# A change to a kernel

A Trainium2 kernel in raw Bass. Each change is traced through the code before it is run; then its result is given, and at the end why.

## The inputs

From the reference program:

~~~python
D_MODEL = 1024
BATCH = 1
SEQ = 256
DEPTH = 2
GRID_W = 64
CTX_LEN = 256
D_MIX = D_MODEL
CONF_W = D_MIX // 4
SCONV_W = D_MIX // 4
LRU_W = D_MIX // 2
MIX_HEAD_DIM = 64
MIX_HEADS = D_MIX // MIX_HEAD_DIM
CONF_K = 31
SCONV_K = 3
LRU_CONV_K = 4
CONF_PAD = ((CONF_K - 1) // 2, (CONF_K - 1) // 2)
SCONV_PAD = ((SCONV_K - 1) // 2, (SCONV_K - 1) // 2)
LRU_PAD = (LRU_CONV_K // 2, LRU_CONV_K - 1 - LRU_CONV_K // 2)
LRU_HEAD_DIM = 64
LRU_HEADS = LRU_W // LRU_HEAD_DIM
LRU_C = 8.0
D_FF = ((8 * D_MODEL // 3 + 127) // 128) * 128
N_EXPERTS = 8
TOP_K = 2
N_DENSE = (DEPTH + 1) // 2
N_MOE = DEPTH // 2
EPS = 1e-6
SPLITS = (CONF_W, 2 * CONF_W, 2 * CONF_W + SCONV_W, 2 * CONF_W + 2 * SCONV_W,
          2 * CONF_W + 3 * SCONV_W, 2 * CONF_W + 3 * SCONV_W + LRU_W)
W_IN_COLS = 2 * CONF_W + 3 * SCONV_W + 2 * LRU_W
C_X_START = SPLITS[4]
C_X_END = SPLITS[5]
kernel_name = 'hybrid_conformer_shortconv_rglru_moe_dit'
~~~

The reference program's inputs, by name, type and shape:

~~~text
x: float32 [1, 256, 1024]
c: float32 [1, 1024]
ctx: float32 [1, 256, 1024]
c_ctx: float32 [1024]
w_mod: float32 [2, 1024, 6144]
b_mod: float32 [2, 6144]
g_norm1: float32 [2, 1024]
g_norm2: float32 [2, 1024]
w_in: float32 [2, 1024, 2304]
conf_w: float32 [2, 31, 256]
conf_b: float32 [2, 256]
conf_ln_g: float32 [2, 256]
conf_ln_b: float32 [2, 256]
sconv_w: float32 [2, 3, 256]
lru_conv_w: float32 [2, 4, 512]
lru_conv_b: float32 [2, 512]
lru_wa: float32 [2, 2, 8, 64, 64]
lru_ba: float32 [2, 2, 512]
lru_wx: float32 [2, 2, 8, 64, 64]
lru_bx: float32 [2, 2, 512]
lru_lam: float32 [2, 2, 512]
g_mix: float32 [2, 1024]
w_out: float32 [2, 1024, 1024]
ffn_w1: float32 [1, 1024, 2816]
ffn_w3: float32 [1, 1024, 2816]
ffn_w2: float32 [1, 2816, 1024]
router_w: float32 [1, 1024, 8]
router_b: float32 [1, 8]
moe_w1: float32 [1, 8, 1024, 2816]
moe_w3: float32 [1, 8, 1024, 2816]
moe_w2: float32 [1, 8, 2816, 1024]
g_final: float32 [1024]
~~~

## The kernel

This version passes the check below. Parts that the changes do not touch are left out, as marked.

~~~python
import concourse.bass as bass
from concourse import mybir
from contextlib import ExitStack
F32 = mybir.dt.float32
F32R = mybir.dt.float32r
I32 = mybir.dt.int32
U32 = mybir.dt.uint32
ALU = mybir.AluOpType
ACT = mybir.ActivationFunctionType
AXX = mybir.AxisListType.X
P = 128
D = 1024
KD = D // P
NC = 256
NX = 256
T = NC + NX
# ... lines 17 to 19 left out
KF = DFF // P
# ... lines 21 to 34 left out
HEADS = D // 64
# ... lines 36 to 40 left out
SPL = 3
WIN_ORDER = [0, 1, 4, 3, 2, 5, 6, 7, 8]
NWIN, NWOUT = 9, 4
UP, DOWN = 2 * KF // 2, KF // 2
PER_EXPERT = UP + DOWN
GROUPS = 4
MOD_W = 32
MOD_K = 4
START_MODS = [(0, 0), (0, 1)]
MIX_MODS = {0: ([(0, 2), (0, 3)], [(0, 4), (0, 5)]), 1: ([(1, 2), (1, 3)], [(1, 4), (1, 5)])}
NORM_MODS = [(1, 0), (1, 1)]
RING = 3
E_SLOT = [j % RING for j in range(PER_EXPERT)]
# ... lines 54 to 84 left out
    for name, rows in parts:
# ... lines 86 to 89 left out
TABLES, COLS = [], 0
# ... lines 91 to 113 left out
            self.marks[name] = self.n
        return 1
SPLIT = [("w_in", 0, c) for c in WIN_ORDER] + [("w_out", 0, c) for c in range(NWOUT)]
for _g in range(2):
# ... lines 118 to 123 stand in the diff
    if c == ("w_out", 0, NWOUT - 1):
        return [(l, q, kq) for l, q in NORM_MODS for kq in range(MOD_K)]
    return []
def schedule():
    chunks = [("mod", l, q, kq) for l, q in START_MODS for kq in range(MOD_K)] + SPLIT[:SPL]
    for n, c in enumerate(SPLIT):
        chunks += SPLIT[n + SPL:n + SPL + 1]
        chunks += [("mod",) + m for m in mods_after(c)]
# ... lines 132 to 136 left out
def program(nc, a, out, known, marks):
    def at(*name):
        return known[name] if known else 1
    ctx = ExitStack()
    with ctx:
# ... lines 142 to 151 left out
        ident = sb("ident", [P, P])
        ones_d = sb("ones_d", [P, P])
        ones_h = sb("ones_h", [P, KD, HEADS])
        eps = sb("eps", [P, 1])
        idle = sb("idle", [P, 1])
# ... lines 157 to 173 left out
        sq = sb("sq", [P, 2, T])
        hid_s = nc.alloc_sbuf_tensor_at("hid_s", [P, 512], F32, offset=cursor[0])
        lt = nc.alloc_sbuf_tensor_at("lt", [P, 4, 16], F32, offset=cursor[0])
        rs = sb("rs", [P, T])
        area = cursor[0]
        h_hi = sb("h_hi", [P, KD, T], F32R)
# ... lines 180 to 211 left out
        y_hi = sb("y_hi", [P, D], F32R)
        y_lo = sb("y_lo", [P, D], F32R)
# ... lines 214 to 252 left out
        before = sb("before", [P, P])
# ... lines 254 to 271 left out
        bank = [ctx.enter_context(nc.psum_tensor(f"bank{i}", [P, 512], F32)) for i in range(8)]
        MOD, STAT = bank[6], bank[7]
        pe_done, act_done, dve_done, pool_done = sem("pe_done"), sem("act_done"), sem("dve_done"), sem("pool_done")
# ... lines 275 to 290 left out
        def free_name(c):
            return ("lo", ORD[c]) if c in ORD else ("used",) + c
        def free_sem(c):
            return dve_done if c in ORD else pe_done
        lo = [0, NC]
        streams = [(0, 1), (1,)]
        def tok(s):
            return slice(s * NC, (s + 1) * NC)
# ... lines 299 to 304 stand in the diff
            v = vp[:, t, NC + 2 * CONF_PAD:].rearrange("p (r w) -> p r w", r=ROWS)
            return v[:, :, k:k + GRID]
        def padded_v(t, s, k):
# ... lines 308 to 313 left out
        def weights(c):
# ... lines 315 to 320 left out
            if c[0] == "w_out":
                return a["w_out"][l].rearrange("(k p) c -> p k c", p=P)[:, :, 256 * c[2]:256 * c[2] + 256]
            if c[0] == "down":
                w = a["ffn_w2"][0].rearrange("(k p) c -> p k c", p=P)
                return w[:, KG * l:KG * l + KG, P * c[2]:P * c[2] + P]
            raise ValueError(c)
        pe_n, act_n, dve_n, pool_n = (Count(marks) for _ in range(4))
        fpe_n, fact_n, fdve_n = (Count(marks) for _ in range(3))
# ... lines 329 to 334 stand in the diff
                       (1, 0): (6, 1), (1, 1): (7, 0), (1, 2): (4, 0), (1, 3): (4, 1), (1, 4): (5, 0),
                       (1, 5): (5, 1)}[l, q]
            return bank[b][:, 256 * half:256 * half + 256]
        def mod_slot(l, q):
            return (6 * l + q) % 2
        def evacuated(c):
            if c[0] == "w_in" and c[2] != 3:
                return act_done, at("evac", ORD[c])
# ... lines 343 to 357 left out
        def y_low(i8, l, ts, dve, V):
            dve.wait_ge(act_done, at("y_hi", l, i8))
            V.scalar_tensor_tensor(h_lo[:, i8, ts], y[:, i8, ts], colv("g_mix", 8 * l + i8),
                                   h_hi[:, i8, ts].bitcast(F32), ALU.mult, ALU.subtract)\
                .then_inc(dve_done, dve_n("y_lo", l, i8))
        block = ctx.enter_context(nc.Block())
        @block.sync
        def _(sp):
            def load(c):
# ... lines 367 to 370 left out
                if c[0] == "up":
                    dst = slot.rearrange("p (k w c) -> p k w c", k=KD, w=2)
                    f = P * (KG * c[1] + c[2])
                    for w, name in enumerate(("ffn_w1", "ffn_w3")):
                        src = a[name][0].rearrange("(k p) c -> p k c", p=P)[:, :, f:f + P]
                        sp.dma_start(dst[:, :, w, :], src).then_inc(raw_in[n % RAW], 16)
                else:
                    k = {"mod": 2, "down": KG}.get(c[0], KD)
                    dst = slot[:, 0:width(c)].rearrange("p (k c) -> p k c", k=k)
                    sp.dma_start(dst, weights(c)).then_inc(raw_in[n % RAW], 16)
            def gate_weights(l):
                for w, name in enumerate(("lru_wa", "lru_wx")):
                    for d in range(2):
                        src = a[name][l, d].rearrange("(t u) i j -> u i t j", u=2)
# ... lines 385 to 391 left out
            first = MOD_K * len(START_MODS)
# ... lines 393 to 401 left out
            def expert_chunk(e, j, slot, landed):
                if j < UP:
                    m, k0, nk, c0, nc_ = UPC[j]
                    src = a[("moe_w1", "moe_w3")[m]][0].rearrange("e (k p) c -> (e k) p c", p=P)
                    src = src[bass.ds(e * KD + k0, nk), :, c0:c0 + nc_]
                    sp.dma_start(slot.rearrange("p (k c) -> p k c", k=nk), src.rearrange("k p c -> p k c"))\
                      .then_inc(landed[E_SLOT[j]], 16)
                else:
                    src = a["moe_w2"][0].rearrange("e (k p) c -> (e k) p c", p=P)
                    src = src[bass.ds(e * KF + 2 * (j - UP), 2), :, :]
# ... lines 412 to 414 left out
            last = {E_SLOT[j]: j for j in range(PER_EXPERT)}
# ... lines 416 to 559 left out
        def _(pe):
            def mm(dst, lhsT, rhs, first, last):
                return nc.tensor.matmul(dst, lhsT, rhs, start=first, stop=last)
# ... lines 563 to 566 left out
            def tables(n):
                _, rows, _ = TABLES[n]
# ... lines 569 to 582 left out
            def columns(l, q):
                pe.wait_ge(dve_done, at("mod_row", l, q))
                if (l, q) == START_MODS[0]:
                    pe.wait_ge(pool_done, at("fold"))
                for t in range(2):
                    o = 96 * l + 16 * q + 8 * t
                    i = mm(MOD[:, o:o + 8], mrow[:, mod_slot(l, q), P * t:P * t + P], fold[:, :], True, True)
                i.then_inc(pe_done, pe_n("mod_col", l, q))
            def modulation(l, q):
                rows = mod_rows(l, q)
                for kq in range(MOD_K):
                    c = ("mod", l, q, kq)
                    slot = POS[c] % RAW
                    pe.wait_ge(raw_in[slot], arrived[c])
                    for kk in range(2):
                        for g in range(GROUPS):
                            o = D * kk + 256 * g
                            i = mm(rows[MOD_W * g:MOD_W * g + MOD_W, :], cc[:, 2 * kq + kk, :], raw[:, slot, o:o + 256],
                                   kq == kk == 0, kq == MOD_K - 1 and kk == 1)
                    i.then_inc(pe_done, pe_n("used", *c))
            def mean_square(l, w, ts, blocks):
                for d in blocks:
                    pe.wait_ge(act_done, at("sq", l, w, d))
                    for g in range(GROUPS):
                        tokens, cols = quarter(ts, g)
                        i = mm(STAT[32 * g:32 * g + 32, cols], ones_d[:, 0:32], sq[:, d % 2, tokens], d == 0, d == KD - 1)
                    i.then_inc(pe_done, pe_n("ms", l, w, d))
            def broadcast(dst, ts, done, count, *name):
                for g in range(GROUPS):
                    tokens, cols = quarter(ts, g)
                    i = mm(dst[:, tokens], ident[:, 32 * g:32 * g + 1].to_broadcast([P, P]), rs[:, cols], True, True)
                i.then_inc(done, count(*name))
            def inverse_root(l, w, ts):
                pe.wait_ge(dve_done, at("r", l, w))
                broadcast(STAT, ts, pe_done, pe_n, "rs", l, w)
            def take(c):
                s = ORD[c]
                pe.wait_ge(dve_done, at("lo", s))
# ... lines 621 to 636 stand in the diff
                    pe.wait_ge(act_done, at("cc"))
                    pe.wait_ge(dve_done, at("xT", "in", KD - 1))
                    modulation(*START_MODS[0])
                    pe.wait_ge(dve_done, at("PT_early"))
                    mean_square(l, 1, slice(0, T), range(KD))
                    inverse_root(l, 1, slice(0, T))
                    modulation(*START_MODS[1])
# ... lines 644 to 648 left out
                for n, c in enumerate(WIN_ORDER):
                    project(("w_in", l, c), slice(0, T) if c in (5, 6) else ts, ("h_lo", l, 1) if n == 0 else None)
                    if l == n == 0:
                        pe.wait_ge(table_in, 16 * sum(len(parts) for parts, _, _ in TABLES[1:]))
# ... lines 653 to 655 left out
                        i.then_inc(pe_done, pe_n("tables"))
                pe.wait_ge(gate_in, 8 * 16 * (l + 1))
                for q in range(8):
# ... lines 659 to 663 left out
                    else:
                        pe.wait_ge(act_done, at("gate_read", l, q - 2))
                    for w in range(2):
                        i = mm(bank[2 * (q % 2) + w][:, :], G[:, 8 * d + 4 * w + t, :], xc[:, t, :], True, True)
                    i.then_inc(pe_done, pe_n("gate", l, q))
                    if q == 3:
# ... lines 670 to 721 stand in the diff
                inverse_root(l, 2, ts)
                if l == 1:
                    break
                for g in range(2):
                    for i11 in range(KG):
# ... lines 727 to 735 left out
                        i.then_inc(pe_done, pe_n("mm", ORD[c]))
# ... lines 737 to 777 left out
            def gather(name, part, b):
                src = (ht_hi, ht_lo)[part]
# ... lines 780 to 784 left out
            def back(d0, done, count, name, x=False, s=False):
                for d in range(d0, d0 + 4):
                    dst = bank[BACK[d // 2]][:, 256 * (d % 2):256 * (d % 2) + 256]
# ... lines 788 to 823 left out
            def turn_bank_free(j, de, ae, sd, sa, top, s):
# ... lines 825 to 828 left out
                _, kind, n = max(u for u in users if u[0] < j)
# ... lines 830 to 904 left out
            def expert(turn_no, top=False, s=True):
# ... lines 906 to 936 left out
                def down(j):
# ... lines 938 to 943 left out
                    for kk in range(2):
                        k = 2 * (j - UP) + kk
                        for half in range(2):
                            cols = slice(D * kk + 512 * half, D * kk + 512 * half + 512)
# ... lines 948 to 1027 left out
            for d in range(KD):
                pe.wait_ge(fin_dve, at("fin_sq", d))
                for g in range(GROUPS):
                    tokens, cols = quarter(slice(0, NX), g)
# ... lines 1032 to 1042 left out
        def _(act):
            def hi(s):
                if s >= len(SPLIT):
                    return
                c = SPLIT[s]
                n = width(c)
                act.wait_ge(raw_in[POS[c] % RAW], arrived[c])
                if s >= SPL:
                    act.wait_ge(pe_done, at("mm", s - SPL))
                nc.scalar.activation(w_hi[:, s % SPL, 0:n], raw[:, POS[c] % RAW, 0:n], ACT.Copy)\
                    .then_inc(act_done, act_n("hi", s))
            def squares(l, w, ts, ready, blocks):
                for d in blocks:
                    act.wait_ge(dve_done, at("xT", *ready, d))
                    if d >= 2:
                        act.wait_ge(pe_done, at("ms", l, w, d - 2))
                    nc.scalar.activation(sq[:, d % 2, ts], xT[:, d, ts], ACT.Square)\
                        .then_inc(act_done, act_n("sq", l, w, d))
            def root(l, w, ts):
                act.wait_ge(pe_done, at("ms", l, w, KD - 1))
                _, cols = quarter(ts, 0)
                nc.scalar.activation(rs[:, cols], STAT[:, cols], ACT.Sqrt, bias=eps[:, :])\
                    .then_inc(act_done, act_n("sd", l, w))
            def h_high(l, w, which, dst, name):
                for d in range(KD):
                    act.wait_ge(dve_done, at("t", l, w, d))
                    for s in which:
                        shift = modT[:, l, 8 * (0 if w == 1 else 3) + d, s:s + 1]
                        ap = dst[:, d, tok(s)] if name == "h_hi" else dst[:, d, :]
                        i = nc.scalar.activation(ap, tb[:, d % 2, tok(s)], ACT.Identity, bias=shift)
                        if s != which[-1]:
                            i.then_inc(act_done, act_n())
# ... lines 1075 to 1080 stand in the diff
                    dims = " ".join(f"a{i}" for i in range(len(src.shape)))
                    flat = src.rearrange(f"{dims} -> ({dims})") if len(src.shape) > 1 else src
                    act.dma_start(rows_sb[row:row + rows, n, :], flat.rearrange("(r c) -> r c", c=P))\
                       .then_inc(table_in if n else early_in, 16)
            act.wait_ge(dve_done, at("PT_early"))
            act.wait_ge(pool_done, at("cc_zero"))
# ... lines 1087 to 1095 stand in the diff
                squares(l, 1, slice(0, T), ("in",) if l == 0 else ("down", 1), range(KD) if l == 0 else [KD - 1])
                root(l, 1, slice(0, T))
                if l == 0:
                    hi(0)
                h_high(l, 1, (0, 1), h_hi, "h_hi")
                for n, c in enumerate(WIN_ORDER):
                    s = ORD[("w_in", l, c)]
                    b = bank[2 * (s % 3):2 * (s % 3) + 2]
                    if (l, n) == (0, 1):
                        act.wait_ge(dve_done, at("lam_abs"))
                        nc.scalar.activation(lt[:, 0, :], lt[:, 0, :], ACT.Exp, scale=-1.0)\
                            .then_inc(act_done, act_n("lam_exp"))
                    act.wait_ge(pe_done, at("mm", s))
                    hi(s + SPL)
                    for t in range(2):
                        last = ("evac", s) if t else ()
# ... lines 1112 to 1131 left out
                        i.then_inc(act_done, act_n(*last))
                def gates(d, t):
# ... lines 1134 to 1137 left out
                    else:
                        act.wait_ge(pe_done, at("mm", ORD[("w_in", l, WIN_ORDER[-1])]))
                    b = bank[2 * (q % 2):2 * (q % 2) + 2]
                    nc.scalar.activation(lr[:, t, :], b[0][:, :], ACT.Tanh, scale=0.5,
                                         bias=colv("lru_ba", 8 * l + q)).then_inc(act_done, act_n())
                    nc.scalar.activation(li[:, t, :], b[1][:, :], ACT.Tanh, scale=0.5,
                                         bias=colv("lru_bx", 8 * l + q)).then_inc(act_done, act_n("gate_read", l, q))
                    act.wait_ge(act_done, act_n.n - 1)
                    k = 8 * l + q
                    nc.scalar.activation(la[:, t, :], lr[:, t, :], ACT.Exp, scale=cln[:, k:k + 1],
                                         bias=cln[:, k:k + 1]).then_inc(act_done, act_n())
                    nc.scalar.activation(lr[:, t, :], lr[:, t, :], ACT.Tanh, scale=clp[:, k:k + 1],
# ... lines 1150 to 1159 stand in the diff
                            .then_inc(act_done, act_n("mult", l, 4 * d + t))
# ... lines 1161 to 1199 stand in the diff
                    break
                h_high(l, 2, (0, 1), h_hi, "h_hi")
                for g in range(2):
                    for i11 in range(KG):
                        s = ORD[("up", g, i11)]
# ... lines 1205 to 1207 left out
                        nc.scalar.activation(tb[:, i11 % 2, :], bank[2 * (s % 3)][:, :], ACT.Silu)\
                            .then_inc(act_done, act_n("silu", g, i11))
                        act.wait_ge(dve_done, at("hid", g, i11))
                        nc.scalar.activation(f_hi[:, i11, :], sq[:, i11 % 2, :], ACT.Copy)\
                            .then_inc(act_done, act_n("f_hi", g, i11))
                        hi(s + SPL)
# ... lines 1214 to 1224 stand in the diff
                for half in range(2):
                    nc.scalar.activation(ht_hi[:, t, 512 * half:512 * half + 512], bank[2 * t + half][:, :], ACT.Copy)\
                        .then_inc(act_done, act_n("ht_hi", t, half))
            act.wait_ge(dve_done, at("gap"))
            nc.scalar.activation(pr[:, :, 1], pr[:, :, 0], ACT.Exp).then_inc(act_done, act_n("gap_exp"))
            Kp, Kd, Ka = (at("per_expert", x) for x in ("pe", "dve", "act"))
            def e_hi(j, shift, level, name):
                act.wait_ge(exp_in[E_SLOT[j]], e_arrived[j] + level)
                if name != "first_hi":
                    act.wait_ge(pe_done, at("e_mm", (j - SPL) % PER_EXPERT) + shift)
                nc.scalar.activation(w_hi[:, j % SPL, :], raw[:, E_SLOT[j], :], ACT.Copy)\
                    .then_inc(act_done, act_n(name, j))
            def gathered(shift, which, part, name, b):
                act.wait_ge(pe_done, at(which, part) + shift)
                dst = (hc_hi, hc_lo)[part]
                for half in range(2):
                    nc.scalar.activation(dst[:, 4 * half:4 * half + 4, :],
                                         bank[b + half][:, :].rearrange("p (k c) -> p k c", c=CAP), ACT.Copy)\
                        .then_inc(act_done, act_n(*(((name if part else name + "_hi"),) if half else ())))
# ... lines 1244 to 1282 left out
            def expert(turn_no, top=False, s=True):
# ... lines 1284 to 1292 left out
                for j in range(PER_EXPERT):
                    n = j + SPL
                    act.wait_ge(pe_done, at("e_mm", j) + pp)
                    if j == PER_EXPERT - 1:
                        act.wait_ge(dve_done, at("e_slot_w") + de)
                        for half in range(2):
                            nc.scalar.activation(y_hi[:, 512 * half:512 * half + 512], bank[2 + half][:, :], ACT.Copy,
                                                 scale=slot_w[:, :]).then_inc(act_done, act_n("e_y_hi", half))
# ... lines 1301 to 1342 left out
            _, cols = quarter(slice(0, NX), 0)
# ... lines 1344 to 1350 left out
        def _(dve):
# ... lines 1352 to 1354 left out
            def low(s):
                if s >= len(SPLIT):
                    return
                n = width(SPLIT[s])
                dve.wait_ge(act_done, at("hi", s))
                V.tensor_tensor(w_lo[:, s % SPL, 0:n], raw[:, POS[SPLIT[s]] % RAW, 0:n],
                                w_hi[:, s % SPL, 0:n].bitcast(F32), ALU.subtract).then_inc(dve_done, dve_n("lo", s))
            def inverse_rms(l, w):
                ts = slice(lo[l] if w == 2 else 0, T)
                dve.wait_ge(act_done, at("sd", l, w))
                _, cols = quarter(ts, 0)
                V.reciprocal(rs[:, cols], rs[:, cols]).then_inc(dve_done, dve_n("r", l, w))
            def normed(l, w, which, low_part):
                def t_of(d):
                    if d >= 2:
                        dve.wait_ge(act_done, at("h_hi", l, w, d - 2) if low_part else at("h", d - 2))
# ... lines 1371 to 1376 left out
                def lo_of(d):
                    dve.wait_ge(act_done, at("h_hi", l, w, d))
# ... lines 1379 to 1384 left out
                dve.wait_ge(pe_done, at("rs", l, w))
                t_of(0)
                for d in range(KD):
                    if d + 1 < KD:
                        t_of(d + 1)
                    if (l, w, d) == (0, 1, 0):
                        low(0)
                    if low_part:
# ... lines 1393 to 1398 stand in the diff
                    dve.wait_ge(pe_done, at("mod_col", (i - 2) // 6, (i - 2) % 6))
                dve.wait_ge(pe_done, at("used", "mod", l, q, MOD_K - 1))
                V.tensor_copy(mrow[:, mod_slot(l, q), :], mod_rows(l, q)).then_inc(dve_done, dve_n("mod_row", l, q))
# ... lines 1402 to 1416 left out
            def to_columns(n):
                _, rows, col = TABLES[n]
# ... lines 1419 to 1449 left out
            def halved():
# ... lines 1451 to 1455 left out
                for name, n in (("conf_w", 124), ("lru_ba", 16), ("lru_bx", 16)):
                    V.tensor_scalar(colv(name, 0, n), colv(name, 0, n), 0.5, None, ALU.mult).then_inc(dve_done, dve_n())
# ... lines 1458 to 1462 left out
            for l in range(2):
# ... lines 1464 to 1470 left out
                def conf_taps(n):
                    for k in [next(taps, None) for _ in range(n)]:
                        if k is None:
                            return
                        for t in range(2):
                            w = colv("conf_w", 62 * l + 2 * k + t)
                            for s in st:
                                out_v, in_v = grid(y[:, t, tok(s)], s), padded_v(t, s, k)
                                own(2 * len(st) - 1)
                                if k == 0:
                                    i = V.tensor_scalar(out_v, in_v, w, colv("conf_b", 2 * l + t), ALU.mult, ALU.add)
# ... lines 1482 to 1487 stand in the diff
                    b = bank[2 * (s0 % 3):2 * (s0 % 3) + 2]
                    dve.wait_ge(pe_done, at("mm", s0))
                    low(s0 + SPL)
# ... lines 1491 to 1499 left out
                    if c == 1:
                        dve.wait_ge(pool_done, at("padded", l))
                        dve.wait_ge(act_done, at("evac", s0))
                        for t in range(2):
                            for s in st:
                                V.scalar_tensor_tensor(padded_v(t, s, CONF_PAD) if s else vp[:, t, CONF_PAD:CONF_PAD + NC],
                                                       grid(sq[:, t, tok(s)], s), 1.0, grid(tb[:, t, tok(s)], s),
                                                       ALU.add, ALU.mult).then_inc(dve_done, dve_n())
# ... lines 1508 to 1511 left out
                    elif c == 3:
                        dve.wait_ge(act_done, at("evac", ORD[("w_in", l, 4)]))
# ... lines 1514 to 1520 left out
                    elif c == 5:
# ... lines 1522 to 1533 left out
                        dve.wait_ge(act_done, at("evac", ORD[("w_in", l, 2)]))
                        V.tensor_tensor(y[:, 2:4, ts], y[:, 2:4, ts], sx[:, :, ts], ALU.mult)\
                            .then_inc(dve_done, dve_n("sx_read", l))
                    elif c == 6:
                        dve.wait_ge(act_done, at("evac", s0))
# ... lines 1539 to 1550 left out
                for d in range(2):
                    for t in range(4):
                        q = 4 * d + t
                        dve.wait_ge(act_done, at("a2", l, q))
                        V.scalar_tensor_tensor(lm[:, t, :], lm[:, t, :], 1.0, lr[:, t, :], ALU.add, ALU.mult)\
                            .then_inc(dve_done, dve_n())
                        V.scalar_tensor_tensor(li[:, t, :], li[:, t, :], 1.0, xc[:, t, :], ALU.add, ALU.mult)\
                            .then_inc(dve_done, dve_n())
                        own(1)
                        V.tensor_scalar(lm[:, t, :], lm[:, t, :], 0.0, None, ALU.max)\
# ... lines 1561 to 1584 stand in the diff
                                                 li[:, t, tok(s)][:, ::-1], lr[:, t, 0:1] if s else 0.0,
                                                 ALU.mult, ALU.add).then_inc(dve_done, dve_n())
                            own()
                        V.tensor_tensor(y[:, 4 + t, ts], y[:, 4 + t, ts], lr[:, t, ts], ALU.add)\
                            .then_inc(dve_done, dve_n())
                        own()
                        g_v = cxp[:, t, lo[l] // NC:2, 2:2 + 256]
                        y_v = y[:, 4 + t, ts].rearrange("p (s w) -> p s w", w=256)
                        if t == 0:
# ... lines 1594 to 1614 stand in the diff
                amplitude(l, 2)
                for c in range(NWOUT):
                    s0 = ORD[("w_out", l, c)]
                    dve.wait_ge(pe_done, at("mm", s0))
                    for t in range(2):
                        d = 2 * c + t
                        for s in st:
                            i = V.scalar_tensor_tensor(xT[:, d, tok(s)], bank[2 * (s0 % 3) + t][:, tok(s)],
# ... lines 1623 to 1629 stand in the diff
                inverse_rms(0, 2)
                normed(0, 2, (0, 1), True)
                for g in range(2):
                    for i11 in range(KG):
                        s0 = ORD[("up", g, i11)]
# ... lines 1635 to 1643 left out
                        if (g, i11) == (0, 0):
                            for m in NORM_MODS:
                                mod_row(*m)
                    for d in range(KD):
                        s0 = ORD[("down", g, d)]
                        dve.wait_ge(pe_done, at("mm", s0))
                        for s in range(2):
                            i = V.scalar_tensor_tensor(xT[:, d, tok(s)], bank[2 * (s0 % 3)][:, tok(s)],
# ... lines 1652 to 1658 stand in the diff
            dve.wait_ge(pe_done, at("logits"))
            V.tensor_copy(lg[:, :, :], MOD[:, LOGIT:LOGIT + 2 * NE].rearrange("p (t e) -> p t e", t=2))\
                .then_inc(dve_done, dve_n())
            own()
# ... lines 1663 to 1676 left out
            V.tensor_tensor(mask[:, :, :], oh[:, 0, :, :], oh[:, 1, :, :], ALU.add).then_inc(dve_done, dve_n("mask"))
            dve.wait_ge(act_done, at("gap_exp"))
            V.tensor_scalar(pr[:, :, 2], pr[:, :, 1], 1.0, None, ALU.add).then_inc(dve_done, dve_n())
            own()
            V.reciprocal(pr[:, :, 2], pr[:, :, 2]).then_inc(dve_done, dve_n())
# ... lines 1682 to 1711 left out
            for t in range(2):
                for half in range(2):
                    cols = slice(512 * half, 512 * half + 512)
# ... lines 1715 to 1930 left out
~~~

## The check

Each version is built for the chip and then run in the instruction-level simulator with its race detector on. The run must end, and the outputs must be finite and agree with the reference within bounds. A version can fail by a data race, a semaphore race, a deadlock, NaN or inf, wrong values, a read of memory that it has not written, or a refusal by the build. The simulator fills memory that was never written with NaN and refuses most reads of bytes that still belong to an earlier tile.

## Change 1, to the kernel above

~~~diff
--- before.py
+++ after.py
@@ -118,6 +118,8 @@
     SPLIT += [("up", _g, i) for i in range(KG)] + [("down", _g, d) for d in range(KD)]
 SPLIT += [("w_in", 1, c) for c in WIN_ORDER] + [("w_out", 1, c) for c in range(NWOUT)]
 ORD = {c: n for n, c in enumerate(SPLIT)}
+NORM_SPLIT = {(0, 2): ORD[("w_out", 0, NWOUT - 1)], (1, 1): ORD[("down", 1, KD - 1)]}
+LATE_SPLIT = set(NORM_SPLIT.values())
 def mods_after(c):
     if c[0] == "w_in" and c[2] == WIN_ORDER[-1]:
         return [(l, q, kq) for batch in MIX_MODS[c[1]] for l, q in batch for kq in range(MOD_K)]
@@ -299,6 +301,9 @@
         def quarter(ts, g):
             n = (ts.stop - ts.start) // GROUPS
             return slice(ts.start + n * g, ts.start + n * g + n), slice(0, n)
+        def head_cols(ts, part):
+            n = (ts.stop - ts.start) // GROUPS
+            return slice(P * part, P * part + n)
         def colv(name, i, n=1):
             return PT[:, COL[name] + i:COL[name] + i + n]
         def vp_x(t, k):
@@ -329,6 +334,8 @@
         xpe_n, xact_n, xdve_n = (Count(marks) for _ in range(3))
         spe_n, sact_n, sdve_n = (Count(marks) for _ in range(3))
         LOGIT, RANK = 256, 288
+        HEAD_SUM = bank[6][:, 256:512]
+        HEAD_BANK = (2, 3, 4, 5, 4, 5, 7, 4)
         BACK = (5, 6, 2, 3)
         def mod_rows(l, q):
             b, half = {(0, 0): (4, 0), (0, 1): (5, 0), (0, 2): (4, 0), (0, 3): (4, 1), (0, 4): (5, 0), (0, 5): (5, 1),
@@ -621,16 +628,36 @@
                 if s >= 3:
                     pe.wait_ge(*evacuated(SPLIT[s - 3]))
                 return (w_hi[:, s % SPL, :], w_lo[:, s % SPL, :]), bank[2 * (s % 3):2 * (s % 3) + 2]
-            def project(c, ts, ready):
+            def project(c, ts, ready, ks=range(KD)):
                 w, banks = take(c)
-                for k in range(KD):
+                for k in ks:
                     if ready:
                         pe.wait_ge(dve_done, at(*ready, k))
                     for t in range(2):
                         o = 256 * k + P * t
                         i = split_mm(banks[t][:, ts], (w[0][:, o:o + P], w[1][:, o:o + P]),
                                      (h_hi[:, k, ts], h_lo[:, k, ts]), k == 0, k == KD - 1)
-                i.then_inc(pe_done, pe_n("mm", ORD[c]))
+                if ks[-1] == KD - 1:
+                    i.then_inc(pe_done, pe_n("mm", ORD[c]))
+            def head_sums(l, ts, dst, blocks):
+                for i8 in blocks:
+                    pe.wait_ge(act_done, at("head_sq", l, i8))
+                    for g in range(GROUPS):
+                        tokens, cols = quarter(ts, g)
+                        rows, w = (4, ones_h[:, i8, 0:4]) if i8 < 2 else (HEADS, ones_h[:, i8, :])
+                        if i8 in (2, 4):
+                            rows, w = 32, ones_h[:, i8:i8 + 2, :].rearrange("p k h -> p (k h)")
+                        i = mm(dst[32 * g:32 * g + rows, cols], w, sq[:, i8 % 2, tokens], i8 in (0, 2, 4), i8 in (1, 3, KD - 1))
+                    i.then_inc(pe_done, pe_n("head_ms", l, i8))
+            def head_factor(l, ts, i8):
+                cols = head_cols(ts, i8 // 4)
+                for g in range(GROUPS):
+                    tokens, _ = quarter(ts, g)
+                    for h in range(2):
+                        c = 32 * g + 2 * i8 + h
+                        i = mm(bank[HEAD_BANK[i8]][64 * h:64 * h + 64, tokens],
+                               ident[:, c:c + 1].to_broadcast([P, 64]), rs[:, cols], True, True)
+                i.then_inc(pe_done, pe_n("head_f", l, i8))
             for l in range(2):
                 ts = slice(lo[l], T)
                 if l == 0:
@@ -670,52 +697,54 @@
                         pe.wait_ge(*evacuated(("w_in", l, WIN_ORDER[-1])))
                         for m in MIX_MODS[l][0]:
                             modulation(*m)
+                        head_sums(l, ts, HEAD_SUM, (2, 3))
                         pe.wait_ge(dve_done, at("conf_u", l))
                         for v in range(2):
                             i = mm(STAT[:, ts], ones_d[:, :], y[:, v, ts], v == 0, v == 1)
                         i.then_inc(pe_done, pe_n("conf_mean", l))
-                for m in MIX_MODS[l][0]:
-                    columns(*m)
-                pe.wait_ge(dve_done, at("conf_c", l, 1))
-                for v in range(2):
-                    pe.wait_ge(act_done, at("conf_sq", l, v))
-                    for g in range(GROUPS):
-                        tokens, cols = quarter(ts, g)
-                        i = mm(STAT[32 * g:32 * g + 32, cols], ones_d[:, 0:32], sq[:, v, tokens], v == 0, v == 1)
-                i.then_inc(pe_done, pe_n("conf_var", l))
-                modulation(*MIX_MODS[l][1][0])
-                pe.wait_ge(dve_done, at("conf_r", l))
-                broadcast(STAT, ts, pe_done, pe_n, "conf_rs", l)
-                modulation(*MIX_MODS[l][1][1])
-                for i8 in range(KD):
-                    pe.wait_ge(act_done, at("head_sq", l, i8))
-                    if i8 == 0:
-                        pe.wait_ge(dve_done, at("conf_n", l, 1))
-                    for g in range(GROUPS):
-                        tokens, cols = quarter(ts, g)
-                        i = mm(STAT[32 * g:32 * g + HEADS, cols], ones_h[:, i8, :], sq[:, i8 % 2, tokens],
-                               i8 == 0, i8 == KD - 1)
-                    i.then_inc(pe_done, pe_n("head_ms", l, i8))
+                    if q == 5:
+                        pe.wait_ge(dve_done, at("conf_c", l, 1))
+                        for v in range(2):
+                            pe.wait_ge(act_done, at("conf_sq", l, v))
+                            for g in range(GROUPS):
+                                tokens, cols = quarter(ts, g)
+                                i = mm(STAT[32 * g:32 * g + 32, cols], ones_d[:, 0:32], sq[:, v, tokens], v == 0, v == 1)
+                        i.then_inc(pe_done, pe_n("conf_var", l))
+                        for m in MIX_MODS[l][0]:
+                            columns(*m)
+                    if q == 6:
+                        pe.wait_ge(dve_done, at("conf_r", l))
+                        broadcast(STAT, ts, pe_done, pe_n, "conf_rs", l)
+                for m in MIX_MODS[l][1]:
+                    modulation(*m)
+                head_sums(l, ts, HEAD_SUM, (0, 1))
+                pe.wait_ge(dve_done, at("conf_n", l, 1))
+                head_sums(l, ts, STAT, (4, 5))
+                pe.wait_ge(dve_done, at("head_r", l, 0))
+                pe.wait_ge(act_done, at("gate_read", l, 7))
+                for i8 in range(4):
+                    if i8 in (2, 3):
+                        pe.wait_ge(dve_done, at("mod_row", *MIX_MODS[l][i8 - 2][1]))
+                    head_factor(l, ts, i8)
                 for m in MIX_MODS[l][1]:
                     columns(*m)
-                pe.wait_ge(dve_done, at("head_r", l))
-                pe.wait_ge(act_done, at("gate_read", l, 7))
-                for i8 in range(KD):
-                    if i8 >= 4:
-                        pe.wait_ge(dve_done, at("y_n", l, i8 - 4))
-                    for g in range(GROUPS):
-                        tokens, cols = quarter(ts, g)
-                        for h in range(2):
-                            c = 32 * g + 2 * i8 + h
-                            i = mm(bank[2 + i8 % 4][64 * h:64 * h + 64, tokens], ident[:, c:c + 1].to_broadcast([P, 64]),
-                                   rs[:, cols], True, True)
-                    i.then_inc(pe_done, pe_n("head_f", l, i8))
-                for c in range(NWOUT):
-                    project(("w_out", l, c), ts, ("y_lo", l) if c == 0 else None)
-                    if c == 0:
-                        pe.wait_ge(act_done, at("head_sd", l))
-                    else:
-                        mean_square(l, 2, ts, (2 * c - 2, 2 * c - 1))
+                head_sums(l, ts, STAT, (6, 7))
+                for k in range(4):
+                    project(("w_out", l, 0), ts, ("y_lo", l), [k])
+                    if k == 0:
+                        pe.wait_ge(dve_done, at("head_r", l, 1))
+                        pe.wait_ge(dve_done, at("y_n", l, 3))
+                        for i8 in (4, 5, 6):
+                            head_factor(l, ts, i8)
+                pe.wait_ge(dve_done, at("y_n", l, 4))
+                head_factor(l, ts, 7)
+                project(("w_out", l, 1), ts, ("y_lo", l), range(4))
+                project(("w_out", l, 0), ts, ("y_lo", l), range(4, KD))
+                project(("w_out", l, 1), ts, ("y_lo", l), range(4, KD))
+                for c in range(1, NWOUT):
+                    if c > 1:
+                        project(("w_out", l, c), ts, ("y_lo", l))
+                    mean_square(l, 2, ts, (2 * c - 2, 2 * c - 1))
                 if l == 0:
                     modulation(*NORM_MODS[0])
                 mean_square(l, 2, ts, (KD - 2, KD - 1))
@@ -1075,6 +1104,8 @@
                     i.then_inc(act_done, act_n(*((name, l, w, d) if name == "h_hi" else (name, d))))
                     if (l, w) == (0, 1) and d in (1, 4):
                         hi(1 + d // 4)
+                    if d == 1 and (l, w) in NORM_SPLIT:
+                        hi(NORM_SPLIT[l, w] + SPL)
             for n, (parts, _, _) in enumerate(TABLES):
                 for name, row, rows in parts:
                     src = a[name]
@@ -1087,9 +1118,9 @@
             for s, name in enumerate(("c_ctx", "c")):
                 i = nc.scalar.activation(cc[:, :, s], colv(name, 0, KD), ACT.Silu)
                 i.then_inc(act_done, act_n(*(("cc",) if s else ())))
-            def root_table():
+            def root_table(function=ACT.Sqrt):
                 act.wait_ge(act_done, act_n.n)
-                nc.scalar.activation(idle[:, :], eps[:, :], ACT.Sqrt).then_inc(act_done, act_n())
+                nc.scalar.activation(idle[:, :], eps[:, :], function).then_inc(act_done, act_n())
             root_table()
             for l in range(2):
                 ts = slice(lo[l], T)
@@ -1150,10 +1181,28 @@
                                          bias=clp[:, k:k + 1]).then_inc(act_done, act_n())
                     act.wait_ge(act_done, act_n.n - 1)
                     nc.scalar.activation(lm[:, t, :], la[:, t, :], ACT.Square).then_inc(act_done, act_n("a2", l, q))
+                def head_square(i8, *ready):
+                    act.wait_ge(dve_done, at(*ready))
+                    if i8 not in (2, 3):
+                        act.wait_ge(pe_done, at("head_ms", l, {0: 2, 1: 3, 4: 0, 5: 1, 6: 4, 7: 5}[i8]))
+                    nc.scalar.activation(sq[:, i8 % 2, ts], y[:, i8, ts], ACT.Square)\
+                        .then_inc(act_done, act_n("head_sq", l, i8))
+                def head_root(part, src):
+                    act.wait_ge(pe_done, at("head_ms", l, (1, KD - 1)[part]))
+                    _, cols = quarter(ts, 0)
+                    nc.scalar.activation(rs[:, head_cols(ts, part)], src[:, cols], ACT.Sqrt, bias=eps[:, :])\
+                        .then_inc(act_done, act_n("head_sd", l, part))
+                def head_out(i8):
+                    act.wait_ge(dve_done, at("y_n", l, i8))
+                    nc.scalar.activation(h_hi[:, i8, ts], y[:, i8, ts], ACT.Copy, scale=colv("g_mix", 8 * l + i8))\
+                        .then_inc(act_done, act_n("y_hi", l, i8))
                 act.wait_ge(dve_done, at("clp"))
                 for d in range(2):
                     for t in range(4):
                         gates(d, t)
+                    if d == 0:
+                        for i8 in (2, 3):
+                            head_square(i8, "sx_read", l)
                     for t in range(4):
                         act.wait_ge(dve_done, at("m", l, 4 * d + t))
                         nc.scalar.activation(lm[:, t, :], lm[:, t, :], ACT.Sqrt, scale=0.25)\
@@ -1161,39 +1210,36 @@
                     if d == 0:
                         for t in range(2):
                             act.wait_ge(dve_done, at("conf_c", l, t))
+                            act.wait_ge(pe_done, at("head_ms", l, 2 + t))
                             nc.scalar.activation(sq[:, t, ts], y[:, t, ts], ACT.Square)\
                                 .then_inc(act_done, act_n("conf_sq", l, t))
-                act.wait_ge(pe_done, at("conf_var", l))
-                _, cols = quarter(ts, 0)
-                nc.scalar.activation(rs[:, cols], STAT[:, cols], ACT.Sqrt, bias=eps[:, :], scale=D / 256)\
-                    .then_inc(act_done, act_n("conf_sd", l))
+                        act.wait_ge(pe_done, at("conf_var", l))
+                        _, cols = quarter(ts, 0)
+                        nc.scalar.activation(rs[:, cols], STAT[:, cols], ACT.Sqrt, bias=eps[:, :], scale=D / 256)\
+                            .then_inc(act_done, act_n("conf_sd", l))
+                        root_table(ACT.Tanh)
                 for t in range(2):
                     act.wait_ge(dve_done, at("conf_n", l, t))
                     nc.scalar.activation(y[:, t, ts], y[:, t, ts], ACT.Silu, scale=colv("conf_ln_g", 2 * l + t),
                                          bias=colv("conf_ln_b", 2 * l + t)).then_inc(act_done, act_n("conf_y", l, t))
                 root_table()
-                def head_out(i8):
-                    act.wait_ge(dve_done, at("y_n", l, i8))
-                    nc.scalar.activation(h_hi[:, i8, ts], y[:, i8, ts], ACT.Copy, scale=colv("g_mix", 8 * l + i8))\
-                        .then_inc(act_done, act_n("y_hi", l, i8))
                 act.wait_ge(act_done, act_n.n)
-                for i8 in range(KD):
-                    act.wait_ge(dve_done, at("y", l, max(i8 - 4, 0)))
-                    if i8 >= 2:
-                        act.wait_ge(pe_done, at("head_ms", l, i8 - 2))
-                    nc.scalar.activation(sq[:, i8 % 2, ts], y[:, i8, ts], ACT.Square)\
-                        .then_inc(act_done, act_n("head_sq", l, i8))
-                act.wait_ge(pe_done, at("head_ms", l, KD - 1))
-                nc.scalar.activation(rs[:, cols], STAT[:, cols], ACT.Sqrt, bias=eps[:, :])\
-                    .then_inc(act_done, act_n("head_sd", l))
-                for i8 in range(KD):
+                for t in range(2):
+                    head_square(t, "conf_n", l, t)
+                head_root(0, HEAD_SUM)
+                for t in range(4):
+                    head_square(4 + t, "y", l, t)
+                head_out(0)
+                head_root(1, STAT)
+                for i8 in range(1, KD):
                     head_out(i8)
                 for c in range(NWOUT):
+                    if c:
+                        squares(l, 2, ts, ("w_out", l), (2 * c - 2, 2 * c - 1))
                     s = ORD[("w_out", l, c)]
                     act.wait_ge(pe_done, at("mm", s))
-                    hi(s + SPL)
-                    if c:
-                        squares(l, 2, ts, ("w_out", l), (2 * c - 2, 2 * c - 1))
+                    if s not in LATE_SPLIT:
+                        hi(s + SPL)
                 squares(l, 2, ts, ("w_out", l), (KD - 2, KD - 1))
                 root(l, 2, ts)
                 if l == 1:
@@ -1214,11 +1260,12 @@
                     if g == 1:
                         root_table()
                     for d in range(KD):
+                        if g == 1 and d:
+                            squares(1, 1, slice(0, T), ("down", 1), [d - 1])
                         s = ORD[("down", g, d)]
                         act.wait_ge(pe_done, at("mm", s))
-                        hi(s + SPL)
-                        if g == 1 and d:
-                            squares(1, 1, slice(0, T), ("down", 1), [d - 1])
+                        if s not in LATE_SPLIT:
+                            hi(s + SPL)
             h_high(1, 2, (1,), hT, "h")
             for t in range(2):
                 act.wait_ge(pe_done, at("ht", t))
@@ -1393,6 +1440,8 @@
                         lo_of(d)
                     if (l, w) == (0, 1) and d in (3, 6):
                         low(d // 3)
+                    if d == 2 and (l, w) in NORM_SPLIT:
+                        low(NORM_SPLIT[l, w] + SPL)
             def mod_row(l, q):
                 i = 6 * l + q
                 if i >= 2:
@@ -1482,6 +1531,14 @@
                                 else:
                                     i = V.scalar_tensor_tensor(out_v, in_v, w, out_v, ALU.mult, ALU.add)
                                 i.then_inc(dve_done, dve_n(*(("conf_u", l) if (k, t, s) == (CONF_K - 1, 1, 1) else ())))
+                def head_inverse(part):
+                    cols = head_cols(ts, part)
+                    dve.wait_ge(act_done, at("head_sd", l, part))
+                    V.reciprocal(rs[:, cols], rs[:, cols]).then_inc(dve_done, dve_n("head_r", l, part))
+                def head_normed(i8):
+                    dve.wait_ge(pe_done, at("head_f", l, i8))
+                    V.tensor_tensor(y[:, i8, ts], y[:, i8, ts], bank[HEAD_BANK[i8]][:, ts], ALU.mult)\
+                        .then_inc(dve_done, dve_n("y_n", l, i8))
                 taps = iter(range(CONF_K))
                 for n, c in enumerate(WIN_ORDER):
                     s0 = ORD[("w_in", l, c)]
@@ -1561,24 +1618,31 @@
                             .then_inc(dve_done, dve_n("m", l, q))
                         if d == 0 and t < 3:
                             conf_taps(2 + 2 * l if t < 2 else CONF_K)
+                        if (d, t) == (1, 0):
+                            dve.wait_ge(pe_done, at("conf_rs", l))
+                            for v in range(2):
+                                V.scalar_tensor_tensor(y[:, v, ts], y[:, v, ts], 1.0, STAT[:, ts], ALU.mult, ALU.mult)\
+                                    .then_inc(dve_done, dve_n("conf_n", l, v))
                     if d == 0:
-                        dve.wait_ge(pe_done, at("conf_mean", l))
-                        for t in range(2):
-                            V.scalar_tensor_tensor(y[:, t, ts], STAT[:, ts], -D / 256, y[:, t, ts], ALU.mult, ALU.add)\
-                                .then_inc(dve_done, dve_n("conf_c", l, t))
+                        dve.wait_ge(pe_done, at("used", "mod", *MIX_MODS[l][0][1], MOD_K - 1))
                         for m in MIX_MODS[l][0]:
                             mod_row(*m)
                     for t in range(4):
-                        if (d, t) == (1, 2):
-                            dve.wait_ge(act_done, at("conf_sd", l))
-                            _, cols = quarter(ts, 0)
-                            V.reciprocal(rs[:, cols], rs[:, cols]).then_inc(dve_done, dve_n("conf_r", l))
                         dve.wait_ge(act_done, at("mult", l, 4 * d + t))
                         V.tensor_tensor(li[:, t, :], lm[:, t, :], li[:, t, :], ALU.mult).then_inc(dve_done, dve_n())
                         own()
                         if d == 0:
                             V.tensor_tensor_scan(y[:, 4 + t, :], la[:, t, :], li[:, t, :], 0.0, ALU.mult, ALU.add)\
                                 .then_inc(dve_done, dve_n("scan", l, 0, t))
+                            if t == 0:
+                                dve.wait_ge(pe_done, at("conf_mean", l))
+                                for v in range(2):
+                                    V.scalar_tensor_tensor(y[:, v, ts], STAT[:, ts], -D / 256, y[:, v, ts], ALU.mult, ALU.add)\
+                                        .then_inc(dve_done, dve_n("conf_c", l, v))
+                            if t == 2:
+                                dve.wait_ge(act_done, at("conf_sd", l))
+                                _, cols = quarter(ts, 0)
+                                V.reciprocal(rs[:, cols], rs[:, cols]).then_inc(dve_done, dve_n("conf_r", l))
                             continue
                         for s in range(2):
                             V.tensor_tensor_scan(lr[:, t, tok(s)][:, ::-1], la[:, t, tok(s)][:, ::-1],
@@ -1594,21 +1658,21 @@
                             dve.wait_ge(act_done, at("evac", ORD[("w_in", l, 8)]))
                         V.tensor_tensor(y_v, y_v, g_v, ALU.mult)\
                             .then_inc(dve_done, dve_n("y", l, t))
-                        if t == 2:
-                            dve.wait_ge(pe_done, at("conf_rs", l))
-                            for v in range(2):
-                                V.scalar_tensor_tensor(y[:, v, ts], y[:, v, ts], 1.0, STAT[:, ts], ALU.mult, ALU.mult)\
-                                    .then_inc(dve_done, dve_n("conf_n", l, v))
-                dve.wait_ge(pe_done, at("used", "mod", *MIX_MODS[l][1][1], MOD_K - 1))
-                for m in MIX_MODS[l][1]:
-                    mod_row(*m)
-                dve.wait_ge(act_done, at("head_sd", l))
-                V.reciprocal(rs[:, cols], rs[:, cols]).then_inc(dve_done, dve_n("head_r", l))
-                for i8 in range(KD):
-                    dve.wait_ge(pe_done, at("head_f", l, i8))
-                    V.tensor_tensor(y[:, i8, ts], y[:, i8, ts], bank[2 + i8 % 4][:, ts], ALU.mult)\
-                        .then_inc(dve_done, dve_n("y_n", l, i8))
+                        if t == 1:
+                            dve.wait_ge(pe_done, at("used", "mod", *MIX_MODS[l][1][1], MOD_K - 1))
+                            for m in MIX_MODS[l][1]:
+                                mod_row(*m)
+                            head_inverse(0)
+                for i8 in range(4):
+                    head_normed(i8)
                     if i8 >= 1:
+                        y_low(i8 - 1, l, ts, dve, V)
+                    if i8 == 1:
+                        head_inverse(1)
+                y_low(3, l, ts, dve, V)
+                for i8 in range(4, KD):
+                    head_normed(i8)
+                    if i8 >= 5:
                         y_low(i8 - 1, l, ts, dve, V)
                 y_low(KD - 1, l, ts, dve, V)
                 modulated(l, 2, 6)
@@ -1623,7 +1687,8 @@
                                                        modT[:, l, 16 + d, s:s + 1], xT[:, d, tok(s)],
                                                        ALU.mult, ALU.add)
                             i.then_inc(dve_done, dve_n(*(("xT", "w_out", l, d) if s == 1 else ())))
-                    low(s0 + SPL)
+                    if s0 not in LATE_SPLIT:
+                        low(s0 + SPL)
                 own()
                 if l == 1:
                     break
@@ -1652,7 +1717,8 @@
                                                        modT[:, 0, 40 + d, s:s + 1], xT[:, d, tok(s)],
                                                        ALU.mult, ALU.add)
                             i.then_inc(dve_done, dve_n(*(("xT", "down", g, d) if s == 1 else ())))
-                        low(s0 + SPL)
+                        if s0 not in LATE_SPLIT:
+                            low(s0 + SPL)
                 own()
             inverse_rms(1, 2)
             normed(1, 2, (1,), False)
~~~

### Trace

1. Hunks in order.
- `NORM_SPLIT`/`LATE_SPLIT`: with KG = 11, ORD of ("w_out",0,3) is 12 and of ("down",1,7) is 50. Splits 15 and 53 move later.
- `head_cols`: rs columns 0.. and 128..
- `HEAD_SUM`: bank 6, columns 256:512. `HEAD_BANK` = 2,3,4,5,4,5,7,4.
- PE: `project` gains `ks`; `head_sums` and `head_factor` are new. The conf variance moves to q==5, its broadcast to q==6, and the w_out projections interleave.
- ACT: late `hi`, `root_table(function)`, `head_square`, `head_root`, and squares before the `mm` wait.
- DVE: late `low`, `head_inverse`, `head_normed`, and moved conf_c, conf_r, conf_n and mod_row.

2. Do the partial sums come out right? i8=2 starts with 32 rows, so row h holds block 2's heads and rows 16..31 hold finite extras. i8=3 adds 16 rows. i8=0 starts with 4 rows; the Trainium skill (PSUM) states that first_mm clears bits of the bank and quadrants, not data. Rows 4..7 therefore keep blocks 2 and 3, and i8=1 adds into rows 0..3. Nothing later adds to the kept rows. This reads ones_h as nonzero only at each block's own two heads, which the old accumulation also needed.

3. The STAT part: i8=4 starts with 32 rows, and 5, 6, 7 add 16 rows without start. Between 5 and 6 the PE writes banks 2..5 and bank 6 only, so no start touches bank 7. Factors for i8 4..7 read rows 8..15, the rows those blocks fill.

4. NaN from unwritten rows? `head_root` reads all 128 partitions. The 32-row start at 2 and at 4 fills every quadrant's 32 rows. Columns: l=0 n=128 and l=1 n=64, and `quarter` writes and reads the same range. rs columns 128..191 or 128..255 are written before `head_factor` 4 through `head_r` part 1. `rs` is [P,512], so this is in bounds.

5. Bank 6 sharing. `columns` for q2 and q3 runs at q==5, after sums 2,3 are complete; its start clears bits only. `columns` for q4 and q5 follows `pe.wait_ge(dve_done, at("head_r", l, 0))`, and that reciprocal waits on `head_sd` part 0, ACT's read of HEAD_SUM. LOGIT at 256 and mod_rows (1,0) in bank 6 belong to other phases.

6. Bank 7. The conf_mean read ends in conf_c, and the variance waits on conf_c. The broadcast waits on conf_r, hence conf_sd. Sums 4,5 wait on conf_n(1), DVE's last STAT read. Factor 6 writes bank 7 after `head_r` part 1, hence after ACT's read. `mean_square` w=2 starts after project waited on y_lo 7, which comes behind y_n 6. The removed `head_sd` wait is covered.

7. Banks 2..5. Gates at odd q use 2 and 3, guarded by gate_read 7. Bank 4 held mod rows 2,3, guarded by mod_row(l,3). Bank 5 held rows 4,5, guarded by mod_row(l,5). Factors 4 and 5 reuse banks 4 and 5 after y_n 3. Factor 7 reuses bank 4 after y_n 4. w_out 0 is ORD 9 or 60, banks 0,1; w_out 1 takes banks 2,3, whose y_n 0 and 1 precede y_n 3. w_out 2 takes banks 4,5 after y_lo 7.

8. sq slots. Squares 2,3 fill slots 0,1 after sx_read. conf_sq t waits head_ms 2+t. head_square(0) follows ACT's own wait on conf_var, so the variance reads are over. 4 waits head_ms 0, 5 waits 1, 6 waits 4, 7 waits 5. The w=2 squares 0,1 follow head_root(1), which waited head_ms 7. Hidden lines may use sq for c 7 and 8; they are not printed.

9. Early reads of y. Squares 2,3 read y[:,2:4] after `dve_n("sx_read", l)`, on the last printed write of those blocks before the norm. head_square(0) and (1) read conf_y's output after `act.wait_ge(act_done, act_n.n)`.

10. Cycle search around the gates. PE q=3: the squares need gates(0,3), whose matmuls are already issued. conf_u needs a2 for q 0..2, available. PE q=5 waits conf_c, which DVE makes after mult(l,0) and scan 0; mult does not need PE q=5. Before it DVE waits only for `used` of mod (l,3), issued at q=3. conf_sd needs conf_var, issued at q=5. conf_r comes after scan 2. PE q=6 needs gate_read 4, which follows conf_sd. conf_rs is then reachable while DVE stands at (1,0). No loop.

11. Tail. PE sums 4,5 need y t0 and t1; DVE delivers them before head_inverse(0) at t==1. That needs head_ms 1, which PE issues first. mod_row(l,4) needs mod_col(l,2), issued at q==5. Factors 0..3 lead DVE to y_n 0, 1; y_low 0 needs ACT's head_out(0), which sits after squares 6 and 7. Square 6 needs head_ms 4, square 7 needs head_ms 5 and y t3; all are earlier. head_ms 7 follows, then head_r 1. PE's project k=0 needs y_lo 0, which DVE issues before head_inverse(1). It closes.

12. `project` pieces: `mm` is incremented only where `ks[-1]` is 7, once per chunk, so its mark stays unique. w_out 0's accumulation in banks 0,1 stays open across factors in other banks. Starts occur only at k==0. Weight slot 0 is not replaced until hi(12) waits mm 9. rs: head_root(0) follows head_ms 1, behind the PE broadcast that read rs; the skill (TensorE) says matmuls complete in program order.

13. Late splits. hi(15) is issued at h_high d==1, before h_hi 2; DVE's low(15) at d==2 comes after waiting h_hi 2, so there is no ACT/DVE cycle. hi(15) waits mm 12, and hi(16) comes later in queue order. Split 53 behaves the same way before the third w_in.

14. Does the delayed release starve the raw ring? Chunk 15 sits at position p; NORM_MODS[0] takes p+1..p+4. `modulation(*NORM_MODS[0])` runs before `mean_square(l, 2, ts, (KD - 2, KD - 1))`, while low(15) follows that mean square through inverse_rms. Chunk p+4 needs the slot of p+4-RAW. With RAW of 5 or more it is an already freed chunk; with 4 or fewer this closes a cycle. The RAW line is left out. RING = 3 concerns the experts only, and 33 chunks divide by 3. Undecided, so no fault is established.

15. Squares ahead of hi in the loops: w_out c needs xT from c-1 and ms two blocks back, which PE issued after project c-1. In down, ACT at d needs ms d-3; PE's placement of those is not shown.

16. Weighing: the printed waits cover every bank and slot change. The riskiest new access is factor 6 in bank 7, closed by the wait on `head_r` part 1. The remaining doubt is step 14, a deadlock if the raw ring has four slots or fewer. The forecast is that the version passes.

Verdict before the run: it passes the check (chance of passing: 71 in 100).

### Result

The version passed the check. It also gave the right result on a Trainium2 chip.

## Why change 1 passed

A near version failed with a data race:

~~~text
PsumBankConflict: PSUM bank conflict (core 0): DVE READ(bank4) and the earlier PE WRITE(bank4) both use PSUM bank 4, partitions 0-31, and nothing orders them: the earlier instruction is PE instruction #641 and engine DVE is only synchronized with PE instructions through #612.
Prior Instruction I-3066 :  PE Matmult out=[dt.float32@bank4_set+256:[[512, 32], [1, 256]]] in=[dt.float32@raw_64_set+5120:[[10240, 128], [1, 256]], dt.float32@cc_55_set+224:[[256, 128], [1, 32]]] start_tensor_calc=False stop_tensor_calc=True tile_size=(128, 32) tile_position=(0, 0) 
[cut]
~~~

From that version to this one:

~~~diff
--- before.py
+++ after.py
@@ -643,12 +643,10 @@
                 for i8 in blocks:
                     pe.wait_ge(act_done, at("head_sq", l, i8))
-                    first, last = i8 in (2, 4), i8 in (1, KD - 1)
                     for g in range(GROUPS):
                         tokens, cols = quarter(ts, g)
-                        if first:
-                            i = mm(dst[32 * g:32 * g + 32, cols],
-                                   ones_h[:, i8:i8 + 2, :].rearrange("p k h -> p (k h)"), sq[:, i8 % 2, tokens], True, False)
-                        else:
-                            i = mm(dst[32 * g:32 * g + HEADS, cols], ones_h[:, i8, :], sq[:, i8 % 2, tokens], False, last)
+                        rows, w = (4, ones_h[:, i8, 0:4]) if i8 < 2 else (HEADS, ones_h[:, i8, :])
+                        if i8 in (2, 4):
+                            rows, w = 32, ones_h[:, i8:i8 + 2, :].rearrange("p k h -> p (k h)")
+                        i = mm(dst[32 * g:32 * g + rows, cols], w, sq[:, i8 % 2, tokens], i8 in (0, 2, 4), i8 in (1, 3, KD - 1))
                     i.then_inc(pe_done, pe_n("head_ms", l, i8))
             def head_factor(l, ts, i8):
@@ -1627,4 +1625,5 @@
                                     .then_inc(dve_done, dve_n("conf_n", l, v))
                     if d == 0:
+                        dve.wait_ge(pe_done, at("used", "mod", *MIX_MODS[l][0][1], MOD_K - 1))
                         for m in MIX_MODS[l][0]:
                             mod_row(*m)
~~~

The easiest place to break is bank 4 in the first modulation batch. `mod_rows` puts (0,2) at `(4, 0)` and (0,3) at `(4, 1)`: two halves of one bank, filled back to back by the PE at q==3. Besides the `mod_col` two rows back, `mod_row` waits only for its own row's last `used`, so copying row 2 could overlap the PE's writes of row 3.

The old code had cover: DVE waited for `conf_mean` first, and the PE issues that after both modulations. This change moves that wait behind scan 0. `dve.wait_ge(pe_done, at("used", "mod", *MIX_MODS[l][0][1], MOD_K - 1))` replaces it, so row 3 is finished before either copy.

The near version lacks exactly this line. Its message shows a PE write at `bank4_set+256`, reading cc at +224, which is 7 × 32: kq 3, kk 1, the final pass of a row in half 1. DVE was synchronized only through #612, not #641. The DVE instruction is cut off; the copy of (l,2), likely with l=0, fits.

The message gives the checker's rule: two engines on one bank and partitions need an order. The Trainium skill's PSUM page says that a different address in the same bank and quadrant still collides. The near version's other difference, the form of the head sums, does not touch this pair.

The trace in hindsight. The forecast was right. The deciding hazard was hardly examined: step 7 treats bank 4 only as later overwritten by the factors, step 10 uses the new `used` wait only in a cycle search, and step 16 names factor 6 in bank 7 as the riskiest.

Step 10 is false in "Before it DVE waits only for `used` of mod (l,3)": before conf_c it also waits for `conf_mean`, for a2 of q=3, and for mult(l,0), and `mod_row` has waits of its own. `conf_mean` is issued at q=3, so no cycle follows.

Step 14 rested on the left-out RAW. The message's raw row pitch of 10240, over a likely slot of 2048, gives 5 slots, and the pass settles the doubt. The pass also settles for the checker the hidden lines in steps 8 and 15.

To carry over. When a wait moves later in a queue, list the reads it also protected; where two rows share a PSUM bank and partitions and the PE fills them back to back, a copy of the first needs a wait that covers the last matmul of the second.
